# A change to a kernel

A Trainium2 kernel in raw Bass. Each change is traced through the code before it is run; then its result is given, and at the end why.

## The inputs

From the reference program:

~~~python
D_MODEL = 1024
BATCH = 1
SEQ = 1024
DEPTH = 2
DEC_BATCH = 8
DEC_SEQ = 4
PAST_LEN = 8192
PAGE_SIZE = 128
N_MIXERS = 2
BRANCH = D_MODEL
HEAD_DIM = 128
N_HEADS = BRANCH // HEAD_DIM
HEAD_DK = HEAD_DIM
HEAD_DV = HEAD_DIM
CONV_W = 3
HGRN_CHUNK = 64
N_CONV_LAYERS = (DEPTH + 1) // 2
N_HGRN_LAYERS = DEPTH // 2
RMS_EPS = 1e-6
LOG_F_FLOOR = -20.0
kernel_name = "hybrid_shortconv_hgrn2_decode_step"
_drawn_inputs = setup_inputs
def setup_inputs(seed: int = 0) -> dict:
    key = jax.random.key(seed)
    ks = jax.random.split(key, 11)
    E = BRANCH
    return {
        "x_prompt": jax.random.normal(ks[0], (BATCH, SEQ, D_MODEL), jnp.float32),
        "x_sample": jax.random.normal(ks[1], (DEC_BATCH, DEC_SEQ, D_MODEL), jnp.float32),
        "state_conv": jax.random.normal(ks[2], (N_CONV_LAYERS, DEC_BATCH, CONV_W - 1, E), jnp.float32),
        "state_hgrn": 0.5 * jax.random.normal(ks[3], (N_HGRN_LAYERS, DEC_BATCH, N_HEADS, HEAD_DK, HEAD_DV), jnp.float32),
        "norm_pre": 1.0 + 0.05 * jax.random.normal(ks[4], (DEPTH, D_MODEL), jnp.float32),
        "w_in": jax.random.normal(ks[5], (DEPTH, D_MODEL, 4 * E), jnp.float32) * D_MODEL ** -0.5,
        "conv_w": jax.random.normal(ks[6], (N_CONV_LAYERS, CONV_W, E), jnp.float32) * CONV_W ** -0.5,
        "hgrn_lb_logits": 0.5 * jax.random.normal(ks[7], (N_HGRN_LAYERS, E), jnp.float32),
        "hgrn_onorm": 1.0 + 0.05 * jax.random.normal(ks[8], (N_HGRN_LAYERS, HEAD_DV), jnp.float32),
        "w_out": jax.random.normal(ks[9], (DEPTH, E, D_MODEL), jnp.float32) * E ** -0.5,
        "norm_post": 1.0 + 0.05 * jax.random.normal(ks[10], (DEPTH, D_MODEL), jnp.float32),
    }
def setup_inputs(seed=0):
    import zlib
    import numpy as np
    out = dict(_drawn_inputs(seed))
    spreads = {}
    factors = {}
    for name, (base, spread) in spreads.items():
        noise = np.random.default_rng([zlib.crc32(name.encode()), seed]).standard_normal(out[name].shape)
        drawn = base * np.exp(spread * noise) if base else spread * noise
        out[name] = __import__('jax').numpy.asarray(drawn.astype(out[name].dtype))
    for name, factor in factors.items():
        out[name] = (out[name] * factor).astype(out[name].dtype)
    return out
~~~

## The kernel

This version passes the check below. Parts that the changes do not touch are left out, as marked.

~~~python
from contextlib import ExitStack
import concourse.bass as bass
from concourse import mybir
F32 = mybir.dt.float32
F32R = mybir.dt.float32r
U8 = mybir.dt.uint8
ALU = mybir.AluOpType
ACT = mybir.ActivationFunctionType
AX = mybir.AxisListType
P = 128
D = 1024
KT = D // P
NP = 1024
NB, NS = 8, 4
NSAMP = NB * NS
T = NP + NSAMP
CH = T // 3
NCH = 3
CK = NP // P
# ... lines 20 to 28 stand in the diff
NQ = 4
KH = KT // 2
PRODUCTS = ("m1", "m2", "m6", "m7", "m5", "m4", "m3")
ORDER2 = (4, 0, 5, 1, 6, 2, 8, 3, 7)
PARTS = 4
class Events:
    def __init__(self, sem, names):
        self.sem, self.names = sem, list(names)
        self.index = {n: k for k, n in enumerate(self.names)}
        self.cursor = 0
    def now(self, name):
        assert self.names[self.cursor % len(self.names)] == name, (name, self.names[self.cursor % len(self.names)])
        self.cursor += 1
        return self.sem
    def many(self, *names):
        for n in names:
            self.now(n)
        return self.sem, len(names)
    def at(self, round_, name):
        return round_ * len(self.names) + self.index[name] + 1
def build(nc, x_prompt, x_sample, state_conv, state_hgrn, norm_pre, w_in, conv_w, lb_logits, onorm,
          w_out, norm_post, y_prompt, y_sample, conv_p, conv_s, hgrn_p, hgrn_s):
    ctx = ExitStack()
    with ctx:
        def sb(name, shape, dt=F32):
            return ctx.enter_context(nc.sbuf_tensor(name, shape, dt))
        def sem(name):
            return ctx.enter_context(nc.semaphore(name))
        REG = 2 * KT * T
        SLOT = 2 * KH * HT
        reg_a = sb("reg_a", [P, REG], F32R)
        reg_b_at = nc.sbuf_base
        reg_b = sb("reg_b", [P, REG], F32R)
        ARENA = 11800
        arena_at = nc.sbuf_base
        arena = sb("arena", [P, ARENA])
        assert arena_at == reg_b_at + 4 * REG
        wsplit = sb("wsplit", [P, 2, 2, KT, P], F32R)
        wraw = sb("wraw", [P, 2, KT, P])
# ... lines 68 to 73 left out
        B_OP = {"m1": operand(reg_a, 0), "m2": operand(reg_a, 1), "m6": operand(reg_a, 2), "m7": operand(reg_a, 3),
                "m5": operand(reg_b, 0), "m4": operand(reg_b, 1), "m3": operand(reg_b, 2)}
        o_raw = nc.alloc_sbuf_tensor_at("o_raw", [P, KT * T], F32, offset=reg_b_at + 4 * 3 * SLOT)
# ... lines 77 to 79 left out
                return [wsplit[:, m, i].rearrange("p k c -> p (k c)") for i in range(2)]
            at = 2 * (m - 2) * D
            return [reg[:, at + i * D:at + (i + 1) * D] for i in range(2)]
        ident = sb("ident", [P, P])
        cst = sb("cst", [P, 65])
        PRE, POST, CW, LBL, ONRM = 0, 2 * KT, 4 * KT, 7 * KT, 8 * KT
# ... lines 86 to 92 stand in the diff
            def __init__(self, at=0):
                self.at = at
            def take(self, n):
                self.at += n
                assert self.at <= ARENA, self.at
                return arena[:, self.at - n:self.at]
        pl = Plan(SLOT)
        c_st = pl.take(KT * 2 * NB)
        c_last = pl.take(KT * 18)
        WORK = pl.at
        st_row = pl.take(D)
        st_vec = pl.take(P)
        st_x = [pl.take(D) for _ in range(3)]
# ... lines 106 to 111 stand in the diff
        c_acc = pl.take(T)
        c_m1 = pl.take(HT)
        c_gate = pl.take(T)
        c_w = pl.take(3)
        c_s3 = pl.take(KH * P)
        RING = 3 * 2 * KH * P
        ring_at = ARENA - RING
        pl.take(ring_at - pl.at)
        c_last18 = pl.take(RING)[:, 0:D]
# ... lines 121 to 132 left out
        A_RAW = {"m1": A11, "m2": A12, "m6": A11, "m7": S3, "m5": A21, "m4": A22, "m3": A12}
        pl = Plan()
        r_am = pl.take(CK * P)
        r_kt = pl.take((CK + 1) * P)
        r_K = pl.take(T)
        r_Q, r_f, r_q, r_kr, r_vr, r_g = [pl.take(T) for _ in range(6)]
# ... lines 139 to 144 stand in the diff
        r_os = sb("r_os", [P, P])
        STK = 3 * NSAMP
        k_stk = r_os
        v_stk = nc.alloc_sbuf_tensor_at("v_stacked", [P, P], F32R, offset=os_at)
        kv_stk = nc.alloc_sbuf_tensor_at("kv_stacked", [P, (CK + 1) * P], F32R, offset=arena_at + 4 * CK * P)
        r_as = sb("r_as", [NSAMP, NSAMP])
        lbh = sb("lbh", [P, 2])
        r_o = r_kr
        r_sq = r_Q
        def rows_at(at):
            return arena[:, at:at + D]
        o_x = [rows_at(i * D) for i in range(3)]
        o_n = [rows_at((3 + i) * D) for i in range(2)]
        o_t = rows_at(5 * D + 224 + T)
        o_g = rows_at(8 * T + 64)
        o_tr = [rows_at(8 * T + 64 + (1 + i) * D) for i in range(2)]
        assert 8 * T + 64 + 3 * D <= ARENA
        y_smp = [rows_at(5 * D), o_tr[0]]
        STAGE_AT = (5 * D + 224 + T + D, 8 * T + 64 + 2 * D)
        stage = [nc.alloc_sbuf_tensor_at(f"sample_stage{i}", [P, 2 * KT * NSAMP], F32R, offset=arena_at + 4 * at)
                 for i, at in enumerate(STAGE_AT)]
# ... lines 166 to 168 left out
        bank = [ctx.enter_context(nc.psum_tensor(f"bank{i}", [P, 512], F32)) for i in range(8)]
        x1_dram = nc.dram_tensor("x1_scratch", (T, D), F32, kind="Internal").ap()
        x_in = [sem(f"x_in{i}") for i in range(3)]
        vec_in, cst_in = sem("vec_in"), sem("cst_in")
        w_in_s = [sem(f"w_loaded{i}") for i in range(2)]
        w_hi, w_lo = sem("w_hi"), sem("w_lo")
# ... lines 175 to 181 stand in the diff
        S_DT = Events(sem("start_dve_split"), ["ta", "tb"])
        S_LO = Events(sem("start_dve_lo"), ["lo"])
        T_DVE = Events(sem("sums_dve"), ["t1", "t3", "t2", "l7", "l6", "l5", "t4", "l4"])
        T_ACT = Events(sem("sums_act"), ["h5", "h7", "h6", "h4"])
        S_PE = Events(sem("start_pe"), ["ta", "tb"])
        eps_set = sem("eps_set")
        K_PE, K_DVE, K_ACT = sem("const_pe"), sem("const_dve"), sem("const_act")
        F_ACT = Events(sem("first_act"), [f"g{q}" for q in range(NQ)])
        F_DVE = Events(sem("first_dve"), ["st", "cw", "a0", "a1", "a2", "last", "o"])
        W_HI = Events(sem("block_hi"), PRODUCTS)
        W_LO = Events(sem("block_lo"), ["s3", "s1", "m1", "m2", "s2", "s4", "m6", "m7", "m5", "m4", "m3"])
        M_PE = Events(sem("block_product"), [f"{m}{q}" for m in PRODUCTS for q in range(2)])
        C_ACT = Events(sem("conv_act"), [f"{s}{side}{q}" for side in "ab" for s in ("m1", "u2", "m7") for q in range(2)]
                       + ["g1", "g0"])
        PAIR = [f"c{x}{{}}{q}" for x in ("11", "22", "21") for q in range(2)]
        C_DVE = Events(sem("conv_dve"), [n.format("a") for n in PAIR] + ["u0", "u10", "u11", "st", "cw", "a0", "a1", "a2", "last"]
                       + [n.format("b") for n in PAIR[0:2]] + ["acc0"] + [n.format("b") for n in PAIR[2:]])
        O_DVE = Events(sem("conv_out_dve"), ["acc10", "acc11", "oz", "o"])
# ... lines 200 to 202 left out
        A_PO = Events(sem("out_act"), ["s0", "s1", "sd1", "sq", "sd2"])
        V_PO = Events(sem("out_dve"), ["t0", "ms", "t1", "rs", "x1", "rs2", "xn"])
        P_TR = Events(sem("turn_pe"), ["ta", "tb"])
        V_TR = Events(sem("turn_dve"), ["ga", "gb", "lo"])
        A_TR = Events(sem("turn_act"), ["hi"])
        A_P2 = Events(sem("out2_act"), ["s0", "s1", "sd1"])
        V_P2 = Events(sem("out2_dve"), ["t0", "ms", "t1", "rs", "x"])
        first_half_x = sem("first_half_x")
        S_ACT = Events(sem("sample_low_act"), ["l0", "l1"])
        S_STG = Events(sem("sample_stage_act"), ["hi", "lo"])
# ... lines 213 to 226 stand in the diff
        g_in = sem("norm_post_in")
        xr_in = [sem(f"residual_in{i}") for i in range(3)]
        stored = [sem(f"rows_stored{i}") for i in range(3)]
        cout = sem("conv_out")
        NW1 = 4
# ... lines 232 to 247 left out
        def rows_of(i):
            return P if i < CK else NSAMP
# ... lines 250 to 252 left out
        def _(sp):
# ... lines 254 to 357 left out
            for i in range(3):
                sp.wait_ge(stored[i], 96 + 16 * (i == (TT - 1) % 3))
        @block.gpsimd
        def _(pool):
            pool.memset(ident[:, :], 0.0).then_inc(pool_ev.now("id0"), 1)
            pool.wait_ge(pool_ev.sem, pool_ev.at(0, "id0"))
            pool.affine_select(out=ident[:, :], in_=ident[:, :], compare_op=ALU.not_equal, fill=1.0, base=0,
                               pattern=[[-1, P]], channel_multiplier=1).then_inc(pool_ev.now("id"), 1)
            for i, m in enumerate(MASKED):
                scr = st_ms[:, 64 * i:64 * i + 64]
                v = scr.rearrange("p (b r) -> p b r", r=m)
                nb = 64 // m
                pool.memset(scr, 1.0).then_inc(pool_ev.now(f"m{m}a"), 1)
                pool.wait_ge(pool_ev.sem, pool_ev.at(0, f"m{m}a"))
                pool.affine_select(out=v, in_=v, compare_op=ALU.is_ge, fill=0.0, base=0,
                                   pattern=[[-2 * m, nb], [0, m]], channel_multiplier=1).then_inc(pool_ev.now(f"m{m}b"), 1)
                pool.wait_ge(pool_ev.sem, pool_ev.at(0, f"m{m}b"))
                pool.affine_select(out=v, in_=v, compare_op=ALU.is_ge, fill=0.0, base=m - 1,
                                   pattern=[[2 * m, nb], [0, m]], channel_multiplier=-1).then_inc(pool_ev.now(f"m{m}c"), 1)
            for g in range(3):
                own = bmask[g * NSAMP:(g + 1) * NSAMP, :]
                pool.memset(own, 1.0).then_inc(pool_ev.now(f"b{g}a"), 1)
                pool.wait_ge(pool_ev.sem, pool_ev.at(0, f"b{g}a"))
                pool.affine_select(out=own, in_=own, compare_op=ALU.is_ge, fill=0.0, base=0,
                                   pattern=[[-NS, NB]], channel_multiplier=1).then_inc(pool_ev.now(f"b{g}b"), 1)
                pool.wait_ge(pool_ev.sem, pool_ev.at(0, f"b{g}b"))
# ... lines 384 to 406 stand in the diff
            pe.wait_ge(pool_ev.sem, pool_ev.at(0, "id"))
            pe.wait_ge(vec_in, 5 * 16)
            nc.tensor.transpose(bank[7][:, 0:65], st_vec[0:65, :], ident[0:65, 0:65]).then_inc(K_PE, 1)
            pe.wait_ge(cst_in, 16)
            for k in range(KT):
# ... lines 412 to 525 left out
            pe.wait_ge(C_DVE.sem, C_DVE.at(KT - 2, "last"))
# ... lines 527 to 534 left out
            def sample_products(k, halves_, w, src, layer, start, stop):
                own = slice(NP, T)
# ... lines 537 to 597 left out
                pe.wait_ge(V_PO.sem, V_PO.at(i - 3, "t1"))
# ... lines 599 to 610 left out
            def level(h, m):
                b = bank[3 + LEVELS.index(m) % 2]
                if m >= 32:
                    for i in range(NP // (2 * m)):
                        at = 2 * i * m
                        mm = nc.tensor.matmul(b[0:m, i * m:(i + 1) * m], r_K[:, at:at + m], r_Q[:, at + m:at + 2 * m],
                                              start=True, stop=True)
                else:
                    for c in range(CK):
                        rhs = r_Q[:, tokens(c)].rearrange("p (b two r) -> p b two r", two=2, r=m)[:, :, 1, :]
                        mm = nc.tensor.matmul(b[:, c * 64:(c + 1) * 64].rearrange("p (b r) -> p b r", r=m),
                                              r_K[:, tokens(c)], rhs, start=True, stop=True)
                mm.then_inc(PR.now(f"L{m}"), 1)
            def turn_output(h):
# ... lines 625 to 627 left out
                nc.tensor.transpose(bank[7][:, 256:256 + NSAMP], r_kt[0:NSAMP, CK * P:],
                                    ident[0:NSAMP, 0:NSAMP]).then_inc(ot_done, 1)
            def rec(h, s, last):
                if s == 0:
                    if last is not None:
                        turn_output(last)
                elif s == 1:
                    for c in range(NCH):
                        pe.wait_ge(bank_free[c], emptied(bank_use(NW2) + 2 + 4 * h))
                    if last is not None:
                        pe.wait_ge(o_rdy, last + 1)
                    pe.wait_ge(VR.sem, VR.at(h, "v3"))
                    for c in range(CK):
                        nc.tensor.transpose(bank[5 + c // 4][:, tokens(c % 4)], r_vr[:, tokens(c)], ident[:, :])
                    nc.tensor.transpose(bank[7][0:STK, 128:256], r_vt[:, CK * P:CK * P + STK], ident[:, :]).then_inc(PR.now("vt"), 1)
                elif s == 3:
                    pe.wait_ge(VR.sem, VR.at(h, "vs"))
                    for c in range(CK):
                        nc.tensor.matmul(bank[3 + c // 4][:, tokens(c % 4)], r_K[:, tokens(c)], r_Q[:, tokens(c)],
                                         start=True, stop=True)
# ... lines 648 to 655 stand in the diff
                    pe.wait_ge(AR.sem, AR.at(h, "kts"))
                    pe.wait_ge(VR.sem, VR.at(h, "kl"))
                    pe.wait_ge(s0_in, h * 16 + 16)
                    pe.wait_ge(VR.sem, VR.at(h, "w4"))
                    level(h, 8)
                    nc.tensor.matmul(bank[7][0:NSAMP, 0:P], r_as[0:NSAMP, :], r_vt[0:NSAMP, CK * P:],
                                     start=True, stop=False)
                    for b in range(NB):
                        mm = nc.tensor.matmul(bank[7][0:NSAMP, 0:P], r_qb[:, b * NSAMP:(b + 1) * NSAMP], r_s[:, tokens(b)],
                                              start=False, stop=(b == NB - 1))
                    mm.then_inc(PR.now("os"), 1)
                elif s == 6:
                    pe.wait_ge(VR.sem, VR.at(h, "w8"))
                    level(h, 16)
                    pe.wait_ge(AR.sem, AR.at(h, "vt"))
# ... lines 671 to 673 left out
                    mm.then_inc(PR.now("us"), 1)
                elif s == MID:
                    pe.wait_ge(VR.sem, VR.at(h, "w16"))
                    level(h, 32)
                elif s == 7:
                    pe.wait_ge(VR.sem, VR.at(h, "w32"))
                    level(h, 64)
                elif s == 8:
                    pe.wait_ge(VR.sem, VR.at(h, "w64"))
                    for c in range(CK):
                        mm = nc.tensor.transpose(bank[5 + c // 4][:, tokens(c % 4)], r_K[:, tokens(c)], ident[:, :])
                    mm.then_inc(PR.now("kt"), 1)
                elif s == 9:
                    pe.wait_ge(AR.sem, AR.at(h, "kt"))
# ... lines 688 to 691 left out
                elif s == 10:
                    pe.wait_ge(VR.sem, VR.at(h, f"s{CK - 1}"))
                    for c in range(CK):
                        dst = bank[3 + c // 4][:, tokens(c % 4)]
# ... lines 696 to 708 left out
                    pe.wait_ge(V_PO.sem, V_PO.at((6, 6, 7)[c], "t1"))
# ... lines 710 to 712 left out
            def iteration(j, last):
                base = NW2 - 1 + 4 * j
# ... lines 715 to 742 left out
            def keep_pace(b, n):
                for k in range(n):
                    nc.tensor.transpose(bank[b][:, 0:P], ident[:, :], ident[:, :])
            for s in range(12):
                if s < 2:
                    runs[s]()
                if s == 4:
                    pe.wait_ge(AR.sem, AR.at(KT - 1, "vt"))
                    keep_pace(5, 8)
# ... lines 752 to 761 stand in the diff
                first_parts(*FILL.get(s, ()))
                for n in FILL2.get(s, ()):
                    part(n, others)
            pe.wait_ge(part_moved, 2 * PARTS - 1)
            turn_output(KT - 1)
            pe.wait_ge(part_moved, 2 * PARTS)
            for n, i in enumerate(ORDER2):
                b = 2 * (n % 4)
                where = ((b, 0), (b + 1, 1))
                if n >= 4:
                    pe.wait_ge(V_P2.sem, V_P2.at(n - 4, "t1"))
                elif n == 1:
# ... lines 774 to 788 left out
        def _(act):
            A = nc.scalar.activation
# ... lines 791 to 809 left out
            def token_hi(q):
                act.wait_ge(S_DT.sem, S_DT.at((2, 4, 6, 8)[q], "tb"))
                for kk in range(2):
                    ins = A(B_OP[(("m1", "m4"), ("m2", "m3"))[kk][q // 2]][0][:, :, q % 2 * QT:(q % 2 + 1) * QT],
                            h_raw[:, kk * KH:(kk + 1) * KH, q * QT:(q + 1) * QT], ACT.Copy)
                ins.then_inc(S_AT.now("hi"), 1)
            us = c_u[:, UL:].rearrange("p (b s) -> p b s", b=NB)
            def first_v(q):
# ... lines 818 to 820 left out
                ins = A(c_u[:, 2 + a:2 + e], bank[b][:, 0:e - a], ACT.Copy)
                if q == NQ - 1:
                    ins = A(us[:, :, 2:], bank[b][:, e - a:QT].rearrange("p (b s) -> p b s", b=NB), ACT.Copy)
# ... lines 824 to 845 left out
            def sums_hi(name, event, dst):
                act.wait_ge(T_DVE.sem, T_DVE.at(0, event))
                kk, tt = {"t1": (0, 0), "t3": (0, 1), "t2": (1, 1), "t4": (1, 0)}[event]
# ... lines 849 to 1002 left out
                        act.wait_ge(VR.sem, VR.at(h, "qc"))
# ... lines 1004 to 1015 left out
            for i in range(TT):
                r = rows_of(i)
                act.wait_ge(V_PO.sem, V_PO.at(i, "ms"))
                root(i, "ms", "sd", r).then_inc(A_PO.now("sd1"), 1)
# ... lines 1020 to 1033 left out
                    squares_y(i + 1)
                else:
                    evac("v", 0, G_IN2 + 1, None)
            turned_hi(TT - 1)
            def turn_hi(h):
                act.wait_ge(o_rdy, h + 1)
# ... lines 1040 to 1046 stand in the diff
                        act.wait_ge(sp_out, h * 16)
                    act.dma_start(states, state_hgrn[0, :, bass.ds(h, 1)].rearrange("b h k v -> k (b h) v")).then_inc(s0_in, 16)
                    act.wait_ge(PR.sem, PR.at(h, "vt"))
                    A(v_stk[0:STK, :], bank[7][0:STK, P:2 * P], ACT.Copy).then_inc(AR.now("vh"), 1)
                    for half in range(2):
                        ins = A(r_vt[:, half * 512:(half + 1) * 512], bank[5 + half][:, :], ACT.Copy)
                    ins.then_inc(AR.now("vt"), 1)
                    if last is not None:
                        turn_hi(last)
                elif s == 4:
                    act.wait_ge(PR.sem, PR.at(h, "kst"))
                    act.wait_ge(pool_rec, h + 1)
                    A(kv_stk[0:STK, CK * P:], bank[7][0:STK, 0:P], ACT.Copy).then_inc(AR.now("kts"), 1)
                elif s == 5:
                    act.wait_ge(PR.sem, PR.at(h, "os"))
                    A(r_os[0:NSAMP, :], bank[7][0:NSAMP, 0:P], ACT.Copy).then_inc(AR.now("os"), 1)
                    act.wait_ge(AR.sem, AR.at(h, "os"))
                    A(bank[7][0:NSAMP, P:2 * P], r_os[0:NSAMP, :], ACT.Square,
                      accum_out=small[0:NSAMP, CK:CK + 1]).then_inc(AR.now("sqs"), 1)
                elif s == 7:
                    act.wait_ge(VR.sem, VR.at(h, "snew"))
                    act.dma_start(hgrn_s[0, :, bass.ds(h, 1)].rearrange("b h k v -> k (b h) v"), states).then_inc(s0_out, 16)
                elif s == 8:
                    act.wait_ge(PR.sem, PR.at(h, "kt"))
                    for half in range(2):
                        ins = A(r_kt[:, half * 512:(half + 1) * 512], bank[5 + half][:, :], ACT.Copy)
                    ins.then_inc(AR.now("kt"), 1)
                elif s == 10:
                    act.wait_ge(PR.sem, PR.at(h, "o1"))
# ... lines 1076 to 1111 left out
            act.wait_ge(VR.sem, VR.at(KT - 1, "lb"))
# ... lines 1113 to 1162 left out
        def _(dve):
# ... lines 1164 to 1177 left out
                dve.wait_ge(S_AN.sem, S_AN.at(i, "sd"))
# ... lines 1179 to 1184 left out
            def token_lo(q):
                dve.wait_ge(S_AT.sem, S_AT.at(q, "hi"))
                cols = slice(q % 2 * QT, (q % 2 + 1) * QT)
                for kk in range(2):
                    op = B_OP[(("m1", "m4"), ("m2", "m3"))[kk][q // 2]]
                    ins = V.tensor_tensor(op[1][:, :, cols], h_raw[:, kk * KH:(kk + 1) * KH, q * QT:(q + 1) * QT],
                                          op[0][:, :, cols].bitcast(F32), ALU.subtract)
                ins.then_inc(S_LO.now("lo"), 1)
            us = c_u[:, UL:].rearrange("p (b s) -> p b s", b=NB)
            accs = c_acc[:, NP:].rearrange("p (b s) -> p b s", b=NB)
            def first_u(q):
# ... lines 1196 to 1199 left out
                ins = V.tensor_tensor(c_u[:, 2 + a:2 + e], c_u[:, 2 + a:2 + e], bank[b][:, 0:e - a], ALU.mult)
                if q == NQ - 1:
                    ins = V.tensor_tensor(us[:, :, 2:], us[:, :, 2:], bank[b][:, e - a:QT].rearrange("p (b s) -> p b s", b=NB),
                                          ALU.mult)
                ins.then_inc(bank_free[(2 * q + 1) % 4], 1)
# ... lines 1205 to 1209 left out
            for i in range(9):
                r = P if i < 8 else NSAMP
                if i < 8:
                    normalise(i + 1)
                for half, name in enumerate(("ta", "tb")):
                    dve.wait_ge(S_PE.sem, S_PE.at(i, name))
                    src = bank[((3, 4), (5, 6))[i % 2][half]][:, :].rearrange("p (k t) -> p k t", k=4)[:, :, 0:r]
                    g = cst[:, PRE + 4 * half:PRE + 4 * half + 4].unsqueeze(2).broadcast_to([P, 4, r])
# ... lines 1218 to 1226 left out
            dve.wait_ge(K_ACT, 1)
            V.reciprocal(st_lb[:, 2], st_lb[:, 1]).then_inc(K_DVE, 1)
            dve.wait_ge(K_DVE, 4)
            V.tensor_tensor(st_lb[:, 3], st_lb[:, 1], st_lb[:, 2], ALU.mult).then_inc(K_DVE, 1)
            dve.wait_ge(K_DVE, 5)
# ... lines 1232 to 1240 stand in the diff
                              .rearrange("p (b w) -> p b w", b=NB)).then_inc(ev.now("st"), 1)
                for w in range(3):
                    ins = V.tensor_copy(c_w[:, w:w + 1], cst[:, bass.ds(j + CW + w * KT, 1)])
                ins.then_inc(ev.now("cw"), 1)
                dve.wait_ge(ev.sem, ev.at(round_, "cw"))
                V.tensor_scalar(c_acc[:, 0:NP], c_u[:, 0:NP], c_w[:, 0:1], None, ALU.mult)
                V.tensor_scalar(accs, us[:, :, 0:NS], c_w[:, 0:1], None, ALU.mult).then_inc(ev.now("a0"), 1)
                for w in (1, 2):
                    dve.wait_ge(ev.sem, ev.at(round_, f"a{w - 1}"))
                    V.scalar_tensor_tensor(c_acc[:, 0:NP], c_u[:, w:w + NP], c_w[:, w:w + 1], c_acc[:, 0:NP],
                                           ALU.mult, ALU.add)
                    V.scalar_tensor_tensor(accs, us[:, :, w:w + NS], c_w[:, w:w + 1], accs, ALU.mult,
                                           ALU.add).then_inc(ev.now(f"a{w}"), 1)
                V.tensor_copy(c_last[:, bass.ds(j * 18, 2)], c_u[:, NP:NP + 2])
                V.tensor_copy(c_last[:, bass.ds(j * 18 + 2, 16)].rearrange("p (b w) -> p b w", b=NB),
                              us[:, :, NS:]).then_inc(ev.now("last"), 1)
            B11, B12 = h_raw[:, 0:KH, 0:HT], h_raw[:, 0:KH, HT:]
            B21, B22 = h_raw[:, KH:, 0:HT], h_raw[:, KH:, HT:]
            def sums_lo(name, hi_name, src, dst):
                dve.wait_ge(T_ACT.sem, T_ACT.at(0, hi_name))
                V.tensor_tensor(B_OP[dst][1], src, B_OP[dst][0].bitcast(F32), ALU.subtract).then_inc(T_DVE.now(name), 1)
            def block_sums(p, *names):
                for name in names:
                    if name == "s3":
                        dve.wait_ge(w_in_s[0], 16 * p + 48)
                        dve.wait_ge(w_in_s[1], 16 * p + 48)
                        ins = V.tensor_tensor(S3, A11, A21, ALU.subtract)
                    elif name == "s1":
                        dve.wait_ge(W_LO.sem, W_LO.at(p, "s3"))
                        ins = V.tensor_tensor(A21, A21, A22, ALU.add)
                    elif name == "s2":
                        dve.wait_ge(W_LO.sem, W_LO.at(p, "m2"))
                        ins = V.tensor_tensor(A11, A21, A11, ALU.subtract)
                    else:
                        dve.wait_ge(W_LO.sem, W_LO.at(p, "s2"))
                        ins = V.tensor_tensor(A12, A12, A11, ALU.subtract)
# ... lines 1277 to 1285 left out
            V.tensor_tensor(B11, B12, B11, ALU.subtract).then_inc(T_DVE.now("t1"), 1)
            dve.wait_ge(T_DVE.sem, T_DVE.at(0, "t1"))
            V.tensor_tensor(B12, B22, B12, ALU.subtract).then_inc(T_DVE.now("t3"), 1)
# ... lines 1289 to 1297 left out
            dve.wait_ge(T_DVE.sem, T_DVE.at(0, "t3"))
            V.tensor_tensor(B22, B22, B11, ALU.subtract).then_inc(T_DVE.now("t2"), 1)
# ... lines 1300 to 1342 left out
            def gated(j):
                own = o_raw[:, bass.ds(j * T, T)]
# ... lines 1345 to 1348 left out
            def conv_pair(j, side, first=False, last=False):
# ... lines 1350 to 1360 left out
                else:
                    for q in range(2):
# ... lines 1363 to 1365 left out
                        ins = V.tensor_tensor(c_u[:, 2 + a:2 + e], bk[:, 0:e - a], c_gate[:, a:e], ALU.mult)
                        if q:
                            ins = V.tensor_tensor(us[:, :, 2:], bk[:, e - a:QT].rearrange("p (b s) -> p b s", b=NB),
# ... lines 1369 to 1416 left out
            def sample_sum(layer, b):
                for half in range(2):
                    own = y_smp[layer][0:NSAMP, half * HALF:(half + 1) * HALF]
# ... lines 1420 to 1440 left out
            def turned(i):
                r = rows_of(i)
                dst = o_tr[i % 2].rearrange("p (k t) -> p k t", k=KT)
# ... lines 1444 to 1488 left out
            def level(h, m):
                dve.wait_ge(VR.sem, VR.at(h, f"u{m // 2}"))
                dve.wait_ge(PR.sem, PR.at(h, f"L{m}"))
                nb = NP // (2 * m)
                kl, _ = pairs(r_K[:, 0:NP], m)
                _, qr = pairs(r_Q[:, 0:NP], m)
                tt = r_tt[:, 0:NP // 2].rearrange("p (b two r) -> p b two r", two=2, r=m // 2)[:, :, :, 0]
                tl, tr = tt[:, :, 0], tt[:, :, 1]
                V.tensor_tensor(qr, qr, tl.unsqueeze(2).broadcast_to([P, nb, m]), ALU.mult)
                V.tensor_tensor(kl, kl, tr.unsqueeze(2).broadcast_to([P, nb, m]), ALU.mult).then_inc(VR.now(f"w{m}"), 1)
                b = bank[3 + LEVELS.index(m) % 2]
                if m >= 32:
                    for i in range(64 // m):
                        rows, cols = slice(2 * i * m, (2 * i + 1) * m), slice((2 * i + 1) * m, (2 * i + 2) * m)
                        dst = r_am[rows, :].rearrange("p (c t) -> p c t", c=CK)[:, :, cols]
                        ins = V.tensor_copy(dst, b[0:m, :].rearrange("p (c t) -> p c t", c=CK)[:, :, i * m:(i + 1) * m])
                else:
                    dst = r_am.rearrange("p (c b two r) -> p c b two r", c=CK, two=2, r=m)[:, :, :, 1, :]
                    shape = [P, CK, 64 // m, m]
                    mask = masks[m][:, :].rearrange("p (b r) -> p b r", r=m)
                    ins = V.copy_predicated(dst, mask.unsqueeze(1).broadcast_to(shape),
                                            b[:, :].rearrange("p (c b r) -> p c b r", c=CK, r=m))
                ins.then_inc(VR.now(f"c{m}"), 1)
                dve.wait_ge(VR.sem, VR.at(h, f"w{m}"))
                V.tensor_tensor(tl, tl, tr, ALU.mult).then_inc(VR.now(f"u{m}"), 1)
            def every(ap, n, i):
                return ap.rearrange("p (b n) -> p b n", n=n)[:, :, i]
            def prepare(h, final=False):
                V.tensor_copy(lbh[:, :].unsqueeze(2), lb[:, :, bass.ds(h, 1)]).then_inc(VR.now("lb"), 1)
                for c in range(NCH):
                    dve.wait_ge(bank_free[c], emptied(bank_use(NW2) + 3 + 4 * h))
                V.tensor_copy(r_vt[:, CK * P:CK * P + STK].rearrange("p (g t) -> p g t", g=3),
                              r_vr[:, NP:].unsqueeze(1).broadcast_to([P, 3, NSAMP])).then_inc(VR.now("v3"), 1)
                if final:
                    dve.wait_ge(E_ACT.sem, E_ACT.at(0, "fa"))
                else:
                    V.tensor_copy(r_Q, r_q).then_inc(VR.now("qc"), 1)
                    dve.wait_ge(VR.sem, VR.at(h, "lb"))
                    V.tensor_scalar(r_K, r_kr, lbh[:, 1:2], None, ALU.mult).then_inc(VR.now("k"), 1)
                    V.tensor_scalar(r_f, r_f, lbh[:, 1:2], lbh[:, 0:1], ALU.mult, ALU.add).then_inc(VR.now("fa"), 1)
                    dve.wait_ge(VR.sem, VR.at(h, "fa"))
                V.tensor_scalar(r_f, r_f, F_FLOOR, None, ALU.max).then_inc(*VR.many(*(("qc", "k", "fa", "f") if final else ("f",))))
                dve.wait_ge(VR.sem, VR.at(h, "f"))
                V.tensor_tensor(r_tt[:, :], every(r_f, 2, 0), every(r_f, 2, 1), ALU.mult).then_inc(VR.now("tt"), 1)
            def gate(h):
                dve.wait_ge(ot_done, h + 1)
                for a, b, src in ((0, 512, bank[5][:, :]), (512, NP, bank[6][:, :]), (NP, T, bank[7][:, 256:256 + NSAMP])):
                    ins = V.scalar_tensor_tensor(r_o[:, a:b], src, cst[:, ONRM:ONRM + 1], r_g[:, a:b], ALU.mult, ALU.mult)
                ins.then_inc(o_rdy, 1)
            def turn_lo(h):
                dve.wait_ge(o_hi, h + 1)
# ... lines 1540 to 1567 stand in the diff
                    V.tensor_tensor(v_stk[third, :], bank[7][third, P:2 * P], v_stk[third, :].bitcast(F32),
                                    ALU.subtract).then_inc(VR.now("vl"), 1)
                    V.tensor_copy(r_vt[0:NSAMP, CK * P:], bank[7][0:NSAMP, P:2 * P]).then_inc(VR.now("vs"), 1)
                    if last is not None and not final:
# ... lines 1572 to 1593 stand in the diff
                    V.tensor_copy(k_stk[:, 0:STK].rearrange("p (g t) -> p g t", g=3),
                                  r_K[:, NP:].unsqueeze(1).broadcast_to([P, 3, NSAMP])).then_inc(VR.now("k3c"), 1)
                elif 4 <= s <= 6:
                    if s == 4:
                        dve.wait_ge(AR.sem, AR.at(h, "kts"))
# ... lines 1599 to 1605 stand in the diff
                    dve.wait_ge(VR.sem, VR.at(h, "u2"))
                    st = r_s.rearrange("p (b v) -> p b v", b=NB)
                    tot = r_tt[:, NP // 2:].rearrange("p (b two) -> p b two", two=2)[:, :, 0]
                    V.tensor_tensor(st, st, tot.unsqueeze(2).broadcast_to([P, NB, P]), ALU.mult).then_inc(VR.now("ss"), 1)
                    dve.wait_ge(VR.sem, VR.at(h, "ss"))
                    for half, name in enumerate(("sn0", "snew")):
                        V.tensor_tensor(r_s[:, half * 512:(half + 1) * 512], r_s[:, half * 512:(half + 1) * 512],
                                        bank[5 + half][:, :], ALU.add).then_inc(VR.now(name), 1)
                    level(h, 64)
                elif s == 9:
                    dve.wait_ge(PR.sem, PR.at(h, "u"))
                    dve.wait_ge(s0_out, h * 16 + 16)
                    for c in range(CK):
                        cols = slice(c * P, (c + 1) * P)
                        src = bank[5 + c // 4][:, (c % 4) * P:(c % 4 + 1) * P]
                        if c == 0:
                            ins = V.tensor_copy(r_s[:, cols], src)
                        else:
                            dve.wait_ge(VR.sem, VR.at(h, f"s{c - 1}"))
                            ins = V.scalar_tensor_tensor(r_s[:, cols], r_s[:, (c - 1) * P:c * P], r_tt[:, c * 64:c * 64 + 1],
                                                         src, ALU.mult, ALU.add)
                        ins.then_inc(VR.now(f"s{c}"), 1)
                elif s == 10:
                    for half in range(2):
                        dve.wait_ge(AR.sem, AR.at(h, f"sq{half}"))
                        V.tensor_reduce(small[:, 4 * half:4 * half + 4], r_sq[:, half * 512:(half + 1) * 512]
                                        .rearrange("p (c v) -> p c v", c=4), AX.X, ALU.add).then_inc(VR.now(f"r{half}"), 1)
                    dve.wait_ge(AR.sem, AR.at(h, "sd"))
                    V.reciprocal(small[:, 32:32 + CK], small[:, 16:16 + CK]).then_inc(VR.now("rs"), 1)
                    dve.wait_ge(AR.sem, AR.at(h, "sds"))
# ... lines 1636 to 1717 left out
~~~

## The check

Each version is built for the chip and then run in the instruction-level simulator with its race detector on. The run must end, and the outputs must be finite and agree with the reference within bounds. A version can fail by a data race, a semaphore race, a deadlock, NaN or inf, wrong values, a read of memory that it has not written, or a refusal by the build. The simulator fills memory that was never written with NaN and refuses most reads of bytes that still belong to an earlier tile.

## Change 1, to the kernel above

~~~diff
--- before.py
+++ after.py
@@ -20,9 +20,9 @@
 EPS = 1e-6
 F_FLOOR = 2.061153622438558e-09
 QSCALE = float(P) ** -0.5
-B4 = 4
-LEVELS = (4, 8, 16, 32, 64)
-MASKED = (4, 8, 16)
+B4, B8 = 4, 8
+LEVELS = (8, 16, 32, 64)
+MASKED = (8, 16)
 TT = CK + 1
 HALF = D // 2
 HT, QT = T // 2, T // 4
@@ -86,7 +86,8 @@
         lb = sb("lb", [P, 2, KT])
         eps = sb("eps", [P, 1])
         masks = {m: sb(f"mask{m}", [P, P // 2], U8) for m in MASKED}
-        mask4 = sb("mask_within4", [P, P])
+        mask8 = sb("mask_within8", [P, P], U8)
+        mask4 = sb("mask_within4", [NSAMP, NSAMP], U8)
         bmask = sb("bmask", [P, NB])
         small = sb("small", [P, 48])
         class Plan:
@@ -106,6 +107,7 @@
         st_n = [pl.take(D) for _ in range(2)]
         st_lb = pl.take(4 * KT).rearrange("p (a k) -> p a k", a=4)
         st_ms = pl.take(len(MASKED) * 64)
+        st_m8, st_m4 = pl.take(P), pl.take(NSAMP)
         pl = Plan(WORK)
         UL = 2 + NP
         c_u = pl.take(UL + NB * (NS + 2))
@@ -139,6 +141,8 @@
         r_vt = pl.take((CK + 1) * P)
         r_s = pl.take(CK * P)
         assert pl.at <= ARENA
+        r_gk, r_gq = arena[:, 0:T], arena[:, T:2 * T]
+        r_kq = arena[:, (2 * CK + 1) * P:(2 * CK + 1) * P + 2 * T]
         r_tt = sb("r_tt", [P, T // 2])
         r_qb = sb("r_qb", [P, NB * (NSAMP + NS)])
         os_at = nc.sbuf_base
@@ -175,7 +179,8 @@
         proj_done = sem("proj_done")
         bank_free = [sem(f"bank_free{i}") for i in range(4)]
         pool_ev = Events(sem("pool_ev"), ["id0", "id"] + [f"m{m}{s}" for m in MASKED for s in "abc"]
-                         + [f"b{g}{s}" for g in range(3) for s in "abc"] + ["d0", "d1", "d2", "qb0"])
+                         + [f"b{g}{s}" for g in range(3) for s in "abc"]
+                         + ["d0", "d1", "d2", "e0", "e1", "e2", "qb0", "as0"])
         S_AN = Events(sem("start_act_norm"), ["sq", "sd"])
         S_AT = Events(sem("start_act_split"), ["hi"])
         S_DN = Events(sem("start_dve_norm"), ["rs", "xn"])
@@ -213,14 +218,14 @@
         S_SUM = Events(sem("sample_sum_dve"), ["y0", "y1"])
         V_Y = Events(sem("out2_sum"), ["y0", "y1"])
         q_sig, z_sig = sem("q_sig"), sem("z_sig")
-        PR = Events(sem("rec_pe"), ["vt", "dg", "L4", "kst", "L8", "os", "L16", "us", "L32", "L64",
+        PR = Events(sem("rec_pe"), ["vt", "dg", "kst", "L8", "os", "L16", "us", "L32", "L64",
                                     "kt", "u", "o0", "o1"])
-        VR = Events(sem("rec_dve"), ["lb", "v3", "qc", "k", "fa", "f", "tt", "g3", "rr", "i1", "it", "i2", "q0", "q2", "q3", "k0", "k2", "k3",
-                                     "vl", "vs", "am", "as", "w2", "u2", "qb", "k3c", "kl", "w4", "c4", "u4", "w8", "c8", "u8", "w16", "c16", "u16", "w32", "c32", "u32", "ss",
+        VR = Events(sem("rec_dve"), ["lb", "v3", "qc", "k", "fa", "f", "tt", "g4", "g3", "ri", "i3", "i2", "i1", "kq",
+                                     "vl", "vs", "u2", "am", "as", "w4", "u4", "qb", "k3c", "kl", "w8", "c8", "u8", "w16", "c16", "u16", "w32", "c32", "u32", "ss",
                                      "sn0", "snew", "w64", "c64", "u64"]
                     + [f"s{c}" for c in range(CK)] + ["r0", "r1", "rs", "rss", "on0", "on1", "ons"])
-        AR = Events(sem("rec_act"), ["vh", "vt", "kts", "os", "sqs", "kt", "sq0", "sq1", "sd", "sds"])
-        pool_rec = sem("rec_pool")
+        AR = Events(sem("rec_act"), ["gc", "vh", "vt", "kts", "os", "sqs", "kt", "sq0", "sq1", "sd", "sds"])
+        pool_rec, pool_one, am_zero = sem("rec_pool"), sem("gate_ones"), sem("am_zero")
         E_ACT = Events(sem("last_head_act"), ["fa", "k", "qc"])
         ot_done, o_rdy, o_hi, o_lo = sem("ot_done"), sem("o_rdy"), sem("o_hi"), sem("o_lo")
         s0_in, s0_out, sp_out = sem("s0_in"), sem("s0_out"), sem("sp_out")
@@ -384,23 +389,32 @@
                 pool.affine_select(out=own, in_=own, compare_op=ALU.is_ge, fill=0.0, base=NS - 1,
                                    pattern=[[NS, NB]], channel_multiplier=-1).then_inc(pool_ev.now(f"b{g}c"), 1)
             pool.wait_ge(pool_ev.sem, pool_ev.at(0, "b2c"))
-            pool.memset(mask4[:, :], 1.0).then_inc(pool_ev.now("d0"), 1)
-            pool.wait_ge(pool_ev.sem, pool_ev.at(0, "d0"))
-            v = mask4[:, :].rearrange("p (b r) -> p b r", r=B4)
-            pool.affine_select(out=v, in_=v, compare_op=ALU.is_ge, fill=0.0, base=0,
-                               pattern=[[-B4, P // B4], [0, B4]], channel_multiplier=1).then_inc(pool_ev.now("d1"), 1)
-            pool.wait_ge(pool_ev.sem, pool_ev.at(0, "d1"))
-            pool.affine_select(out=v, in_=v, compare_op=ALU.is_ge, fill=0.0, base=0,
-                               pattern=[[B4, P // B4], [1, B4]], channel_multiplier=-1).then_inc(pool_ev.now("d2"), 1)
+            for scr, n, blk, ev in ((st_m8, P, B8, "d"), (st_m4[0:NSAMP, :], NSAMP, B4, "e")):
+                pool.memset(scr, 1.0).then_inc(pool_ev.now(ev + "0"), 1)
+                pool.wait_ge(pool_ev.sem, pool_ev.at(0, ev + "0"))
+                v = scr.rearrange("p (b r) -> p b r", r=blk)
+                pool.affine_select(out=v, in_=v, compare_op=ALU.is_ge, fill=0.0, base=0,
+                                   pattern=[[-blk, n // blk], [0, blk]], channel_multiplier=1).then_inc(pool_ev.now(ev + "1"), 1)
+                pool.wait_ge(pool_ev.sem, pool_ev.at(0, ev + "1"))
+                pool.affine_select(out=v, in_=v, compare_op=ALU.is_ge, fill=0.0, base=0,
+                                   pattern=[[blk, n // blk], [1, blk]], channel_multiplier=-1).then_inc(pool_ev.now(ev + "2"), 1)
             pool.memset(r_qb[:, :], 0.0).then_inc(pool_ev.now("qb0"), 1)
+            pool.memset(r_as[:, :], 0.0).then_inc(pool_ev.now("as0"), 1)
             def spread_v(h):
+                if h:
+                    pool.wait_ge(ot_done, h)
+                ones = arena[:, 0:2 * T].rearrange("p (g b n) -> p g b n", g=2, n=B8)[:, :, :, B4 - 1]
+                pool.memset(ones, 1.0).then_inc(pool_one, 1)
+                pool.wait_ge(VR.sem, VR.at(h, "kq"))
+                pool.memset(r_am, 0.0).then_inc(am_zero, 1)
                 pool.wait_ge(VR.sem, VR.at(h, "vs"))
                 pool.tensor_tensor(kv_stk[0:STK, 0:NB * P].rearrange("p (b v) -> p b v", b=NB),
                                    v_stk[0:STK, :].bitcast(F32).unsqueeze(1).broadcast_to([STK, NB, P]),
                                    bmask[0:STK, :].unsqueeze(2).broadcast_to([STK, NB, P]),
                                    ALU.mult).then_inc(pool_rec, 1)
-            spread_v(0)
-            with pool.Fori(1, KT) as h:
+            for k in range(3):
+                pool.wait_ge(stored[k], 48)
+            for h in range(KT):
                 spread_v(h)
         @block.tensor
         def _(pe):
@@ -648,8 +662,6 @@
                     nc.tensor.matmul(bank[7][0:NSAMP, 0:NSAMP], r_K[:, NP:], r_Q[:, NP:], start=True,
                                      stop=True).then_inc(PR.now("dg"), 1)
                 elif s == 4:
-                    pe.wait_ge(VR.sem, VR.at(h, "w2"))
-                    level(h, 4)
                     pe.wait_ge(VR.sem, VR.at(h, "k3c"))
                     nc.tensor.transpose(bank[7][0:STK, 0:P], k_stk[:, 0:STK], ident[:, :]).then_inc(PR.now("kst"), 1)
                 elif s == 5:
@@ -752,10 +764,10 @@
                 if s == 7:
                     rec(KT - 1, MID, KT - 2)
                     pe.wait_ge(VR.sem, VR.at(KT - 1, "c16"))
-                    keep_pace(3, 8)
+                    keep_pace(4, 8)
                 if s == 8:
                     pe.wait_ge(VR.sem, VR.at(KT - 1, "c32"))
-                    keep_pace(4, 6)
+                    keep_pace(3, 6)
                 rec(KT - 1, s, KT - 2)
                 if s == 1:
                     runs[2]()
@@ -1040,7 +1052,17 @@
                 A(reg_b[:, bass.ds(h * 2 * T, T)], r_o, ACT.Copy).then_inc(o_hi, 1)
             states = r_s.rearrange("p (b v) -> p b v", b=NB)
             def rec(h, s, last):
-                if s == 1:
+                if s == 0:
+                    if last is not None:
+                        act.wait_ge(ot_done, last + 1)
+                    act.wait_ge(VR.sem, VR.at(h, "tt"))
+                    gates = r_f.rearrange("p (b n) -> p b n", n=B8)
+                    two = r_tt[:, :].rearrange("p (b n) -> p b n", n=B4)
+                    for dst, n, src in ((r_gk, 2, gates[:, :, 3]), (r_gk, 1, two[:, :, 1]),
+                                        (r_gq, 4, gates[:, :, 4]), (r_gq, 5, two[:, :, 2])):
+                        ins = A(dst.rearrange("p (b n) -> p b n", n=B8)[:, :, n], src, ACT.Copy)
+                    ins.then_inc(AR.now("gc"), 1)
+                elif s == 1:
                     if last is None:
                         act.wait_ge(V_TR.sem, V_TR.at(TT - 1, "lo"))
                     else:
@@ -1232,9 +1254,11 @@
             V.tensor_tensor(lb[:, 0], st_lb[:, 3], st_lb[:, 3], ALU.subtract).then_inc(K_DVE, 1)
             dve.wait_ge(K_DVE, 6)
             V.tensor_scalar(lb[:, 1], lb[:, 0], -1.0, 1.0, ALU.mult, ALU.add).then_inc(K_DVE, 1)
-            dve.wait_ge(pool_ev.sem, pool_ev.at(0, "qb0"))
+            dve.wait_ge(pool_ev.sem, pool_ev.at(0, "as0"))
             for i, m in enumerate(MASKED):
                 V.tensor_copy(masks[m][:, :], st_ms[:, 64 * i:64 * i + 64])
+            V.tensor_copy(mask8[:, :], st_m8)
+            V.tensor_copy(mask4[:, :], st_m4[0:NSAMP, :])
             V.memset(c_u[:, 0:2], 0.0)
             def taps(j, ev, round_):
                 V.tensor_copy(us[:, :, 0:2], c_st[:, bass.ds(j * 2 * NB, 2 * NB)]
@@ -1540,28 +1564,34 @@
                 V.tensor_tensor(reg_b[:, bass.ds(h * 2 * T + T, T)], r_o, reg_b[:, bass.ds(h * 2 * T, T)].bitcast(F32),
                                 ALU.subtract).then_inc(o_lo, 1)
             def rec(h, s, last, final=False):
-                one, two, three = [r_am[:, i * (T // B4):(i + 1) * (T // B4)] for i in range(3)]
-                f1, f2, f3 = [every(r_f, B4, i) for i in (1, 2, 3)]
-                t1 = every(r_tt[:, :], 2, 1)
+                f1, f2, f5, f6, f7 = [every(r_f, B8, i) for i in (1, 2, 5, 6, 7)]
+                t1, t2, t3 = [every(r_tt[:, :], B4, i) for i in (1, 2, 3)]
+                gk, gq = [[every(g, B8, i) for i in range(B8)] for g in (r_gk, r_gq)]
                 if s == 0:
                     if final:
                         dve.wait_ge(E_ACT.sem, E_ACT.at(0, "qc"))
                     if last is not None:
                         gate(last)
                     dve.wait_ge(VR.sem, VR.at(h, "tt"))
-                    V.tensor_tensor(one, f1, t1, ALU.mult).then_inc(VR.now("g3"), 1)
+                    V.tensor_tensor(gq[7], t2, t3, ALU.mult).then_inc(VR.now("g4"), 1)
+                    V.tensor_tensor(gk[0], f1, t1, ALU.mult)
+                    V.tensor_tensor(gq[6], f6, t2, ALU.mult).then_inc(VR.now("g3"), 1)
                     dve.wait_ge(VR.sem, VR.at(h, "g3"))
-                    V.reciprocal(one, one).then_inc(VR.now("rr"), 1)
-                    dve.wait_ge(VR.sem, VR.at(h, "rr"))
-                    V.tensor_tensor(two, one, t1, ALU.mult).then_inc(VR.now("i1"), 1)
-                    V.tensor_tensor(three, one, f1, ALU.mult).then_inc(VR.now("it"), 1)
-                    dve.wait_ge(VR.sem, VR.at(h, "it"))
-                    V.tensor_tensor(one, three, f3, ALU.mult).then_inc(VR.now("i2"), 1)
+                    V.reciprocal(gk[7], gq[7])
+                    V.reciprocal(gq[0], gk[0]).then_inc(VR.now("ri"), 1)
+                    dve.wait_ge(VR.sem, VR.at(h, "ri"))
+                    V.tensor_tensor(gk[6], gk[7], f7, ALU.mult)
+                    V.tensor_tensor(gq[1], gq[0], f1, ALU.mult).then_inc(VR.now("i3"), 1)
+                    dve.wait_ge(VR.sem, VR.at(h, "i3"))
+                    V.tensor_tensor(gk[5], gk[6], f6, ALU.mult)
+                    V.tensor_tensor(gq[2], gq[1], f2, ALU.mult).then_inc(VR.now("i2"), 1)
+                    dve.wait_ge(VR.sem, VR.at(h, "i2"))
+                    V.tensor_tensor(gk[4], gk[5], f5, ALU.mult).then_inc(VR.now("i1"), 1)
                 elif s == 1:
-                    dve.wait_ge(VR.sem, VR.at(h, "i2"))
-                    for ap, i, factor, name in ((r_Q, 0, two, "q0"), (r_Q, 2, f2, "q2"), (r_Q, 3, t1, "q3"),
-                                                (r_K, 0, f1, "k0"), (r_K, 2, one, "k2"), (r_K, 3, three, "k3")):
-                        V.tensor_tensor(every(ap, B4, i), every(ap, B4, i), factor, ALU.mult).then_inc(VR.now(name), 1)
+                    dve.wait_ge(VR.sem, VR.at(h, "i1"))
+                    dve.wait_ge(AR.sem, AR.at(h, "gc"))
+                    dve.wait_ge(pool_one, h + 1)
+                    V.tensor_tensor(r_kq, r_kq, arena[:, 0:2 * T], ALU.mult).then_inc(VR.now("kq"), 1)
                     dve.wait_ge(PR.sem, PR.at(h, "vt"))
                     dve.wait_ge(AR.sem, AR.at(h, "vh"))
                     third = slice(2 * NSAMP, 3 * NSAMP)
@@ -1572,22 +1602,27 @@
                         turn_lo(last)
                 elif s == 3:
                     dve.wait_ge(PR.sem, PR.at(h, "dg"))
-                    dve.wait_ge(VR.sem, VR.at(h, "k3"))
-                    for half in range(2):
-                        ins = V.tensor_tensor(r_am[:, half * 512:(half + 1) * 512].rearrange("p (c t) -> p c t", c=4),
-                                              bank[3 + half][:, :].rearrange("p (c t) -> p c t", c=4),
-                                              mask4[:, :].unsqueeze(1).broadcast_to([P, 4, P]), ALU.mult)
-                    ins.then_inc(VR.now("am"), 1)
-                    V.tensor_tensor(r_as[:, :], bank[7][0:NSAMP, 0:NSAMP], mask4[0:NSAMP, 0:NSAMP],
-                                    ALU.mult).then_inc(VR.now("as"), 1)
-                    four = [ap.rearrange("p (b n) -> p b n", n=B4) for ap in (r_Q, r_K)]
-                    for i, ap in enumerate(four):
-                        ins = V.tensor_tensor(ap, ap, every(r_tt[:, :], 2, i).unsqueeze(2).broadcast_to([P, T // B4, B4]),
-                                              ALU.mult)
-                    ins.then_inc(VR.now("w2"), 1)
-                    dve.wait_ge(VR.sem, VR.at(h, "w2"))
+                    dve.wait_ge(am_zero, h + 1)
                     V.tensor_tensor(every(r_tt[:, :], 2, 0), every(r_tt[:, :], 2, 0), every(r_tt[:, :], 2, 1),
                                     ALU.mult).then_inc(VR.now("u2"), 1)
+                    for half in range(2):
+                        ins = V.copy_predicated(r_am[:, half * 512:(half + 1) * 512].rearrange("p (c t) -> p c t", c=4),
+                                                mask8[:, :].unsqueeze(1).broadcast_to([P, 4, P]),
+                                                bank[3 + half][:, :].rearrange("p (c t) -> p c t", c=4))
+                    ins.then_inc(VR.now("am"), 1)
+                    V.copy_predicated(r_as[:, :], mask4[:, :], bank[7][0:NSAMP, 0:NSAMP]).then_inc(VR.now("as"), 1)
+                    dve.wait_ge(VR.sem, VR.at(h, "u2"))
+                    quads = every(r_tt[:, :], 2, 0)
+                    for i, ap in enumerate((r_Q, r_K)):
+                        whole = ap[:, 0:NP].rearrange("p (b n) -> p b n", n=B8)
+                        V.tensor_tensor(whole, whole, every(quads[:, 0:NP // B4], 2, i).unsqueeze(2)
+                                        .broadcast_to([P, NP // B8, B8]), ALU.mult)
+                        own = ap[:, NP:].rearrange("p (b two n) -> p b two n", two=2, n=B4)[:, :, i]
+                        ins = V.tensor_tensor(own, own, every(quads[:, NP // B4:], 2, i).unsqueeze(2)
+                                              .broadcast_to([P, NB // 2, B4]), ALU.mult)
+                    ins.then_inc(VR.now("w4"), 1)
+                    tl, tr = [every(r_tt[:, 0:NP // 2], B4, 2 * i) for i in range(2)]
+                    V.tensor_tensor(tl, tl, tr, ALU.mult).then_inc(VR.now("u4"), 1)
                     V.tensor_copy(r_qb[:, :].rearrange("p (b s) -> p b s", b=NB)[:, :, 0:NS],
                                   r_Q[:, NP:].rearrange("p (b s) -> p b s", b=NB)).then_inc(VR.now("qb"), 1)
                     dve.wait_ge(pool_rec, h + 1)
@@ -1599,7 +1634,8 @@
                         second = slice(NSAMP, 2 * NSAMP)
                         V.tensor_tensor(kv_stk[second, CK * P:], bank[7][second, 0:P],
                                         kv_stk[second, CK * P:].bitcast(F32), ALU.subtract).then_inc(VR.now("kl"), 1)
-                    level(h, 1 << (s - 2))
+                    else:
+                        level(h, 1 << (s - 2))
                 elif s == 7:
                     level(h, 32)
                     dve.wait_ge(PR.sem, PR.at(h, "us"))
~~~

### Trace

1. Hunks in order.
 - Constants: `LEVELS` and `MASKED` lose 4; `B8` is added.
 - Masks: `mask8` [128,128] U8 and `mask4` [32,32] U8.
 - Plan: scratch `st_m8`, `st_m4`.
 - Views: `r_gk`, `r_gq`, `r_kq` over `arena`.
 - Events: Pool gains e0..e2 and as0; PR loses L4; VR is rewritten; AR gains gc; `pool_one` and `am_zero` are new.
 - Pool: two masks, a zeroed `r_as`, ones and `r_am` memsets in `spread_v`, waits on `stored`, and an unrolled loop over heads.
 - PE: level 4 goes, and `keep_pace` swaps banks 3 and 4.
 - ACT: a new s == 0 part.
 - DVE: mask copies, gates in blocks of 8, s1, s3, and no level at s4.

2. Views. `r_am` is columns 0..1023, `r_kt` 1024..2175, `r_K` 2176..3231, `r_Q` 3232..4287 (T = 1056). `r_kq` starts at 17·128 = 2176 and is 2112 long, so it ends at 4288: exactly K then Q. `r_gk` is 0..1055 and `r_gq` 1056..2111, inside `r_am`, `r_kt` and `kv_stk` (1024..2175).

3. Are all eight gate positions written before `kq` reads them? For gk: 0, 4, 5, 6, 7 by DVE, 1 and 2 by ACT, 3 by Pool. For gq: 0, 1, 2, 6, 7 by DVE, 4 and 5 by ACT, 3 by Pool. `kq` waits on i1, gc and `pool_one`, which covers all three engines.

4. Gate values. gk0 = f1·f2·f3 and gq0 is its reciprocal; gq1 = gq0·f1 = 1/(f2 f3); gq2 = 1/f3. gq7 = f4..f7; gk7 is its reciprocal; gk6 = gk7·f7, gk5 = gk6·f6, gk4 = 1/f4. Each query and key is scaled about the boundary between positions 3 and 4, so an unmasked product has the right decay. The floor to the fourth power is about 1.8e-35, whose reciprocal is finite. Masked scores can be large, but `copy_predicated` selects instead of multiplying.

5. After the scores, w4 multiplies Q by the first quad and K by the second for the 1024 prompt columns. In the 32 sample columns a block of 8 holds two samples: i = 0 corrects Q of the first, i = 1 corrects K of the second. The other halves are already relative to their own start or end. `quads` has 264 entries: 256 for the prompt and 8 for samples, so [P,4,4] shapes match. Arithmetic is sound.

6. Event order. DVE emits g4, g3, ri, i3, i2, i1, kq, vl, vs, then u2, am, as, w4, u4, qb, k3c, then kl, w8. That equals the VR list. `gc` stands first in AR. Pool emits d0..d2, e0..e2, qb0, as0 as listed. No assertion follows from these.

7. Banks. `LEVELS.index` now puts L8 and L32 in bank 3, L16 and L64 in bank 4. L8 waits w4, after am read both banks; L16 waits w8, also after am; L32 waits w16, which follows c8; L64 waits w32, which follows c16. `keep_pace(4, 8)` follows c16 and `keep_pace(3, 6)` follows c32. The swap is consistent.

8. Zeros. Pool zeroes `r_am` after kq and posts `am_zero`; DVE waits `am_zero` at h + 1. `r_as` is zeroed once, and only masked-in places are ever rewritten. DVE waits as0 before the mask copies, so `mask8` and `mask4` have finished sources. Closed.

9. Reuse across heads: ACT waits `ot_done` at last + 1, DVE does so in `gate(last)`, Pool waits `ot_done` at h. The earlier head's readers of `r_am` and `r_kt` lie before that event on PE.

10. Pool at head 0. Previously its first write to `arena` came after VR "vs". Now `pool.memset(ones, 1.0)` runs after only `stored[k]` at 48. Its columns 3, 11, ... up to 2107 lie in `o_x[0]`, `o_x[1]` and the start of `o_x[2]`. V_PO lists "x1" and then "rs2", "xn", so reads of the x1 rows by DVE and ACT may come after the point at which a store can start. Does the store wait for xn? Those lines are left out, so this stays open as a possible second race.

11. DVE s3, walked through. Old code: w2, then `dve.wait_ge(VR.sem, VR.at(h, "w2"))`, then u2 and the `r_qb` copy. New code: wait u2, whole Q, own Q, whole K, own K with w4, then u4, qb, `dve.wait_ge(pool_rec, h + 1)`, k3c. There is no wait on w4 anywhere on DVE in this stretch.

12. What do those three read or write? u4 overwrites `tl`, the even quads that the Q multiply read. qb reads `r_Q[:, NP:]`, written by own Q. k3c reads `r_K[:, NP:]`, written by own K, the very instruction that posts w4.

13. Does `pool_rec` order k3c? Pool posts it after waiting "vs", and vs precedes w4. So `pool_rec` says nothing of w4. The next VR wait, in `level(h, 8)` on u4, comes after k3c is issued.

14. Does issue order suffice on this engine? The Trainium skill's VectorE page says the pipeline drain is not a visibility fence, that a same-engine read-after-write is not made safe by it, and that the vendor's compiler treats such an edge as needing a semaphore. It also measures that one intervening op removes the stale read on silicon; u4 and qb stand between own K and k3c, so the chip's data may come out right.

15. The race detector goes by ordering, though. The printed code consistently waits on such DVE edges with ops between: `a0` in the taps, and in this very hunk `wait_ge(..."u2")` with am and as between. The missing wait on w4 leaves r_Q to qb and r_K to k3c without an ordering event, for h = 0, a middle head and h = 7 alike.

16. Weighing. Values, event lists, masks and banks hold. The fault met first is in s3 of the first head: qb reading `r_Q[:, NP:]`, then k3c reading `r_K[:, NP:]`, unordered with their writers because the wait on w2 left without a successor on w4. Pool's early ones memset over `o_x` is a second, hidden-line-dependent suspicion of the same class. The forecast is a data race; a pass remains possible if in-order execution on one engine counts as order.

Verdict before the run: it fails with a data race (chance of passing: 27 in 100).

### Result

The version failed with a data race.

~~~text
RaceCondition: Single-core race (core 0)
WRITE(arena) without proper synchronization with prior op READ(arena) which is DVE instruction #586, but this WRITE is only synchronized with DVE instructions through #582.
Prior Instruction I-6291 : DVE TensorScalarPtr wait:S[out_dve]>=62 out=[dt.float32@arena_set+3072:[[11800, 32], [1, 1024]]] in=[dt.float32@arena_set+2048:[[11800, 32], [1, 1024]], dt.float32@small_set+7:[[48, 32], [1, 1]]] op0=AluOpType.mult reverse0=False op1=AluOpType.bypass reverse1=False apply_transpose=False is_tensor_scalar_addr=False is_scalar_tensor_tensor=False is_tensor_tensor_scan=False negate_second_output=False  update:S[out_dve]++1
Current Instruction I-364 :  PL Memset wait:S[rows_stored2]>=48 out=[dt.float32@arena_set+3:[[11800, 128], [8, 264]]] mode=Const constant=1065353216  update:S[gate_ones]++1
~~~

## Trying a fix

Step 10 found it: the `Memset` waiting `rows_stored2` at 48 overwrites `o_x[2]` (columns 2048 on), which DVE #586, tile 8's `xn` (waits `rs2`, 62; posts 63), still reads. Pool needs that event. Steps 11 to 13's missing `w4` wait is mended too.

~~~diff
--- before.py
+++ after.py
@@ -415,4 +415,5 @@
             for k in range(3):
                 pool.wait_ge(stored[k], 48)
+            pool.wait_ge(V_PO.sem, V_PO.at(TT - 1, "xn"))
             for h in range(KT):
                 spread_v(h)
@@ -1622,4 +1623,5 @@
                                               .broadcast_to([P, NB // 2, B4]), ALU.mult)
                     ins.then_inc(VR.now("w4"), 1)
+                    dve.wait_ge(VR.sem, VR.at(h, "w4"))
                     tl, tr = [every(r_tt[:, 0:NP // 2], B4, 2 * i) for i in range(2)]
                     V.tensor_tensor(tl, tl, tr, ALU.mult).then_inc(VR.now("u4"), 1)
~~~

Count 63 places every `o_x` read of the first output phase before Pool's ones, and the `w4` wait orders u4, qb and k3c. Count 63 does not depend on a later Pool step, and DVE itself posts `w4` just before it waits for it, so no deadlock is expected. The main risk is the wider gate writes of head 0 by DVE and ACT: they reach `o_x[1]` and `o_x[2]`, and their order after the stores likely rests on left-out waits. A pass is favoured. Chance of passing: 77 in 100.

The patched version passed the check.

The run confirms that waiting for `xn` of the last tile and for "w4" removes the reported race and leaves no other report; the patched version was not run on a chip. The first wait cures the fault and keeps the change: it only holds back head 0's ones until that `xn` has run. The "w4" wait was not tested alone. The risk that the forecast saw in head 0's gate writes, a guess at left-out lines, did not show. Count 63 alone does not cover "every `o_x` read": the stores read `o_x` too, and the `stored[k]` waits that stay cover those. That it covers ACT's reads for `sq` is inferred from the event names, since those lines are left out.

## Why change 1 failed

The deciding rule is the detector's, as its message states it: a write has to be ordered after an earlier read of the same bytes. A completed store of the rows orders that store and what it waited for, and not another engine's read that it did not wait for. Before the change, Pool's recurrence writes waited for `VR` "vs", which DVE posts far later in its own stream than `xn`. The Trainium skill's Big Picture page calls unsynchronised concurrent access to the same memory a real hazard, so a chip could read 1.0 in place of sample values.

The trace in hindsight. The verdict, a data race, was right, but its leading cause was not the one reported. Step 16 says "The fault met first is in s3 of the first head"; the message names Pool's memset instead. Step 10 had held that memset as a second suspicion and left it open because the store's wait is unprinted. The result settles that doubt.

Step 10 is also false in "its first write to `arena` came after VR "vs"": the setup memsets of `st_ms` write `arena` earlier. Only the recurrence's first Pool write came after "vs".

The missing wait of steps 11 to 15 is supplied in the patched version. Whether the detector would have reported it alone was not run.

To carry over. When a change lets an engine write a reused buffer earlier, list every reader of the old contents on all engines and see that the write is ordered after each: a store's completion covers the store and what it waited for, not another engine's read that the store did not wait for.
